# A change to a kernel

A Trainium2 kernel in raw Bass. Each change is traced through the code before it is run; then its result is given, and at the end why.

## The inputs

From the reference program:

~~~python
D_MODEL = 1024
BATCH = 1
SEQ = 256
DEPTH = 1
CHUNK = 64
Q_BLOCK = 128
SB_HEADS = 8
SB_HEAD_DIM = 64
SB_WIDTH = SB_HEADS * SB_HEAD_DIM
RW_HEADS = 8
RW_HEAD_DIM = 64
RW_WIDTH = RW_HEADS * RW_HEAD_DIM
W_LORA = 64
A_LORA = 64
G_LORA = 128
GN_EPS = RW_HEAD_DIM * 1e-5
N_BRANCH = 2
SB_COLS = 3 * SB_WIDTH
RW_COLS = 3 * RW_WIDTH + W_LORA + A_LORA + G_LORA
GATE_COLS = N_BRANCH * D_MODEL
IN_COLS = SB_COLS + RW_COLS + GATE_COLS
D_FF = ((8 * D_MODEL + 3 * 256 - 1) // (3 * 256)) * 256
RMS_EPS = 1e-6
MEM_LEN = 256
ATT_WIDTH = D_MODEL // 2
HEAD_DIM = 64
N_ATT_HEADS = ATT_WIDTH // HEAD_DIM
CONV_WIDTH = D_MODEL - ATT_WIDTH
CONV_K = 3
DILATED_PATTERNS = ((128, 1), (512, 4), (2048, 16))
N_MEM_HEADS = 4
MEM_HEAD_DIM = D_MODEL // N_MEM_HEADS
D_FF_2 = 4 * D_MODEL
NORM_EPS = 1e-6
NEG_INF = -1e30
IN_COLS_2 = 3 * ATT_WIDTH + 3 * CONV_WIDTH
_drawn_inputs = setup_inputs
def setup_inputs(seed=0):
    out = dict(first_inputs(seed))
    for name, value in second_inputs(seed + 1).items():
        if name != "x":
            out[name + "_2"] = value
    return out
def setup_inputs(seed=0):
    import zlib
    import numpy as np
    out = dict(_drawn_inputs(seed))
    spreads = {}
    factors = {'lnx_b': 4.558,
     'g_mix_2': 6.088,
     'g_attn_out_2': 8.0,
     'g_conv_out_2': 8.0,
     'g_xattn_2': 8.0,
     'g_mem_2': 8.0,
     'g_mlp_2': 7.439,
     'g_final_2': 2.725}
    for name, (base, spread) in spreads.items():
        noise = np.random.default_rng([zlib.crc32(name.encode()), seed]).standard_normal(out[name].shape)
        drawn = base * np.exp(spread * noise) if base else spread * noise
        out[name] = __import__('jax').numpy.asarray(drawn.astype(out[name].dtype))
    for name, factor in factors.items():
        out[name] = (out[name] * factor).astype(out[name].dtype)
    return out
~~~

## The kernel

This version passes the check below. Parts that the changes do not touch are left out, as marked.

~~~python
import concourse.bass as bass
from concourse import mybir
from contextlib import ExitStack
import numpy as np
P = 128
SEQ = 256
NT = SEQ // P
D = 1024
KD = D // P
HW = 512
NPAIR = HW // P
HD = 64
NH = HW // HD
CHUNK = 64
# ... lines 15 to 33 left out
def shape_constants():
# ... lines 35 to 39 left out
        at = sum(x.shape[1] for x in parts[kind])
# ... lines 41 to 43 left out
    same = (i // CHUNK) == (j // CHUNK)
# ... lines 45 to 48 left out
    ci, cj = i % CHUNK, np.arange(CHUNK)[None, :]
    put("incl", (ci <= cj) * 1.0, "f16")
# ... lines 51 to 64 left out
    put("reset", (t % CHUNK != 0) * 1.0, "f16")
    put("gather", np.concatenate([np.arange(NH)[None, :] == 2 * f + i // HD for f in range(NPAIR)], 1) * 1.0)
# ... lines 67 to 70 left out
def block_kernel(nc, A, out, dbg=None):
# ... lines 72 to 79 left out
    with ctx:
        def at(name, kb, shape, dt=f32):
            return nc.alloc_sbuf_tensor_at(name, shape, dt, offset=BASE + int(kb * KB))
        sems = {}
        def sem(name):
            if name not in sems:
                sems[name] = ctx.enter_context(nc.semaphore(name))
            return sems[name]
# ... lines 88 to 99 left out
        W = 109
        gates = at("gates", W, [P, 16, SEQ])
        sboh = at("sboh", W + 16, [P, NPAIR, SEQ], f32r)
        sbol = at("sbol", W + 20, [P, NPAIR, SEQ], f32r)
# ... lines 104 to 113 left out
        krs = at("krs", W + 94, [NH, SEQ])
# ... lines 115 to 129 left out
        XT = at("XT", W + 54, [P, 2, NH, HD])
        Tm = at("Tm", W + 58, [P, 2, NH, HD])
        TT = at("TT", W + 62, [P, 2, NH, HD])
        Gm = at("Gm", W + 66, [P, 2, NH, HD])
        at_ = at("a_tok", W + 94, [P, NT, HW])
        AK = at("AK", XR, [P, 2, NH, HD])
        vt_ = at("v_tok", W + 46, [P, NT, HW])
        WT = at("WT", W + 54, [P, 2, NT, NPAIR, HD])
        AV = at("AV", W + 66, [P, 2, NH, HD])
        U0 = at("U0", W + 58, [P, 2, NH, HD])
        kt_ = at("k_tok", XR, [P, NT, HW])
        RK = at("RK", W + 66, [P, 2, NH, HD])
        bt_ = at("b_tok", W + 94, [P, NT, HW])
        RB = at("RB", W + 62, [P, 2, NH, HD])
        St = at("St", W + 74, [P, 4, NPAIR, HD])
        dS = at("dS", W + 70, [P, NPAIR, HD])
        yT = at("yT", A0, [P, NPAIR, SEQ])
        Uc = at("Uc", A0 + 4, [P, 2, NH, HD])
        yc = at("yc", A0 + 8, [P, NPAIR, SEQ])
        yq = at("yq", W + 42, [P, NPAIR, P])
        bon = at("bon", XR, [P, NPAIR, SEQ])
        rkk = at("rkk", W + 78, [P, NPAIR, SEQ])
        grs = at("grs", W + 36, [NH, SEQ])
        rwoh = at("rwoh", W + 32, [P, NPAIR, SEQ], f32r)
        rwol = at("rwol", W + 50, [P, NPAIR, SEQ], f32r)
        mh = at("mh", A0, [P, KD, SEQ], f32r)
        ml = at("ml", A0 + 8, [P, KD, SEQ], f32r)
        gmix = at("gmix", W + 38, [P, D])
        gffn = at("gffn", W + 42, [P, D])
        gfin = at("gfin", W + 46, [P, D])
        tmp = at("tmp", W + 16, [P, NT, D])
        junk = at("junk", W + 54, [P, D])
# ... lines 162 to 211 left out
        PS = ctx.enter_context(nc.psum_tensor("PS", [P, 8 * 512], f32))
        def bank(b):
            return PS[:, b * 512:(b + 1) * 512]
# ... lines 215 to 217 left out
        def tiles(banks):
            a, b = banks
            return PS[:].rearrange("p (b h t) -> p b h t", b=8, h=2)[:, a:b + 1:b - a]
        def C(name):
            a, b = CCOL[name]
            return cst[:, a:b]
# ... lines 224 to 253 left out
        U_SO = [cols_unit(A["w_sb_out"][0], 512 * c, 512) for c in range(2)]
# ... lines 255 to 282 left out
        FILL2 = U_CV + U_KM[2:]
        raw_loaded = [sem(f"raw_loaded{i}") for i in range(RING)]
        FF_BODY, FF_TURNS = 2, (FF_CHUNKS - 3) // 2
        FF2_BODY, FF2_TURNS = 6, (FF2_CHUNKS - 4) // 6
        FF_STEP, FF2_STEP = 3 * FF_BODY, 2 * FF2_BODY
        FF_FIRST, FF2_FIRST = U_F["g", 2], U_M["u", 2]
        VM_BANKS = (0, 1, 4, 5)
        MLP_BANKS = ((2, 3), (0, 1))
# ... lines 291 to 296 stand in the diff
        def from_bank(b):
            return lambda f: (b + f // 2, f % 2)
        def with_next(f):
            return f // 2 * 2 + 1
        def alone_last(f):
            return (0, 1, 2, 3, 7, 6, 6, 7)[f]
        def paired(f):
            return 2 + f // 2, f % 2
# ... lines 305 to 361 left out
        @block.tensor
        def _(pe):
            def mm(o, l, r, start, stop, **kw):
                return nc.tensor.matmul(o, l, r, start=start, stop=stop, **kw)
            def slot(h):
                return 4 * (h % 2) + h // 2
            def split(u, n, later=0):
                if u not in EARLY:
# ... lines 370 to 376 stand in the diff
                if st and u not in EARLY:
                    for k in range(kt):
                        pe.wait_ge(norm_sem(st, "hi"), nth(st, "hi", k + 1))
                        for f in range(n // P):
                            o = PS[:, b * 512 + f * SEQ:b * 512 + (f + 1) * SEQ]
                            fs = slice(f * P, (f + 1) * P)
                            mm(o, wh[:, k, fs], hi[:, k, :], k == 0 and f == 0, False, skip_group_check=True)
                            mm(o, wl[:, k, fs], hi[:, k, :], False, False, skip_group_check=True)
                        if between and k == 0:
                            between(k)
# ... lines 387 to 392 left out
                if u in EARLY:
                    w = EARLY[u]
                    for part in range(UNIT // w):
                        ks = range(part * w // n, (part + 1) * w // n)
                        if between:
                            between(part)
# ... lines 399 to 409 left out
                        if (part + 1) * w < UNIT:
                            pe.wait_ge(sem(f"part_split{u}"), part + 1)
                        else:
                            pe.wait_ge(sem("unit_split"), u + 1)
                        for k in ks:
                            for f in range(n // P):
                                last = mm(PS[:, b * 512 + f * SEQ:b * 512 + (f + 1) * SEQ], wl[:, k, f * P:(f + 1) * P], hi[:, k, :],
                                          False, k == kt - 1, skip_group_check=True)
# ... lines 418 to 424 stand in the diff
                        fs = slice(f * P, (f + 1) * P)
                        mm(o, wh[:, k, fs], hi[:, k, :], k == 0, False)
                        mm(o, wh[:, k, fs], lo[:, k, :], False, False)
                        last = mm(o, wl[:, k, fs], hi[:, k, :], False, k == kt - 1)
                    if between and f < n // P - 1:
                        between(f)
                last.then_inc(sem("units_used"), 1)
            def by_feature_wide(u, both, banks, later=0, before=None, between=None, amidst=None, first=None):
                n = units[u][1]
                wh, wl = split(u, n, later)
                for f in range(2):
# ... lines 436 to 438 left out
                    o = bank(banks[f])
                    for k in range(KD):
                        if amidst:
                            amidst(f, k)
# ... lines 443 to 445 left out
                    if f == 0:
                        if first:
                            last.then_inc(sem(first), 1)
                        if between:
                            between()
                last.then_inc(sem("units_used"), 1)
            def by_token(u, hi, lo, k0, b, first, end, later=0, between=None):
# ... lines 453 to 460 left out
                for k, t, c in steps:
                    ts = slice(t * P, (t + 1) * P)
                    o = bank(b[t * nc_ + c] if isinstance(b, tuple) else b + t * nc_ + c)
# ... lines 464 to 467 left out
                    if end and k == kt - 1 and (t, c) != (NT - 1, nc_ - 1):
                        last.then_inc(sem("part_done"), 1)
                        if between:
                            between(t, c)
                last.then_inc(sem("units_used"), 1)
            def turn_in(st, src, t, f, place):
                b, c = place(f)
                o = b * 512 + c * SEQ + t * P
                last = nc.tensor.transpose(PS[:, o:o + P], src[:, t, f * P:(f + 1) * P], C("ident"))
# ... lines 477 to 486 left out
            def keys_around(st, u):
                def amidst(f, k):
# ... lines 489 to 493 left out
                by_feature_wide(u, memhl, KM_BANKS, amidst=amidst)
            def early_rows(st):
                def between(t, c):
# ... lines 497 to 503 left out
                return between
# ... lines 505 to 548 left out
            def gather_squares(f, k):
# ... lines 550 to 556 left out
                last = mm(PS[0:NH, 4 * 512:4 * 512 + SEQ], C("gather")[:, NH * j:NH * (j + 1)], kq[:, j, :], j == 0, j == NPAIR - 1)
                if j == NPAIR - 1:
                    last.then_inc(sem("kk_ss"), 1)
            def spread_norms(f, k):
# ... lines 561 to 565 left out
                last = mm(PS[:, 4 * 512 + j * SEQ:4 * 512 + (j + 1) * SEQ], C("spread")[0:NH, j * P:(j + 1) * P], krs[:], True, True)
                if j == NPAIR - 1:
                    last.then_inc(sem("kk_spread"), 1)
            for i, u in enumerate(U_RW):
                if i >= 3:
                    pe.wait_ge(sem("out_evac"), i - 2)
                by_feature(u, xh, xl, RW_BANK[i], None if i else "n1", amid_first(i), 0, gather_squares if i == 5 else None)
            for i, u in enumerate(U_QK):
# ... lines 574 to 577 left out
                by_feature_wide(u, xhl, QK_BANKS[i % 2], amidst=None if i else spread_norms)
            for i, u in enumerate(U_V):
                by_token(u, xh, xl, 4 * i, 2, i == 0, i == 1)
                if i == 0:
# ... lines 582 to 587 left out
                    for j in range(NPAIR):
                        last = mm(PS[:, 6 * 512 + j * SEQ:6 * 512 + (j + 1) * SEQ], C("blockones"), rkk[:, j, :], True, True)
# ... lines 590 to 594 left out
            def tokens(src, j0, done, crossed=False):
                for tt in range(NT):
                    for j in range(NPAIR):
                        if crossed and tt == 1:
                            for c in range(2):
                                last = mm(PS[half(1 - c), (2 + tt) * 512 + j * P:(2 + tt) * 512 + (j + 1) * P],
                                          src[:, j0 + j, P + c * CHUNK:P + (c + 1) * CHUNK], C("ident"), True, True)
                            continue
                        last = nc.tensor.transpose(PS[:, (2 + tt) * 512 + j * P:(2 + tt) * 512 + (j + 1) * P],
                                                   src[:, j0 + j, tt * P:(tt + 1) * P], C("ident"))
                last.then_inc(sem(done), 1)
            def pairs(l, r, done, b=2, crossed=False):
                for tt in range(NT):
                    for j in range(NPAIR):
                        for c in range(2):
                            ts = slice(tt * P + c * CHUNK, tt * P + (c + 1) * CHUNK)
# ... lines 611 to 617 left out
            def out_of(lhs, rhs):
                for s_ in range(NH):
                    for c, tt in TURN:
                        yield c, tt, s_, half(c ^ tt), 2 + c, lhs(c, tt, s_), rhs(c, tt, s_)
            def back_to(lhs, rhs):
                for s_ in range(NH):
# ... lines 624 to 638 left out
            def turned(v):
                n = HD // 2
                for c, tt, s_, h, b, l, r in out_of(lambda c, tt, s_: Tm[half(c), c ^ tt, s_, :],
                                                    lambda c, tt, s_: halves(C("ident")[half(c), half(c)], v, 1)):
# ... lines 643 to 654 left out
            def before(i):
                if i == 1:
                    pe.wait_ge(sem("pair_ready"), 3)
# ... lines 658 to 688 left out
            def behind(i):
                if i == 0:
                    pe.wait_ge(sem("pair_ready"), 1)
                    pairs(eX, kk, "pair_mm")
                elif i < 6:
                    join(i)
                    if i in (2, 3):
                        pe.wait_ge(sem("pair_ready"), 4)
                        pe.wait_ge(sem("tok_ready"), i - 1)
                        for j in range(NPAIR):
                            last = nc.tensor.transpose(PS[:, 7 * 512 + j * P:7 * 512 + (j + 1) * P],
                                                       rw[:, 8 + j, (i - 2) * P:(i - 1) * P], C("ident"))
                        last.then_inc(sem("tok_T"), 1)
                elif i == 6:
                    pe.wait_ge(sem("tt_ready"), 6)
                    for tt in range(NT):
                        for h in range(NH):
# ... lines 706 to 711 left out
                else:
                    pe.wait_ge(sem("tok_ready"), 4)
                    tokens(kk, 0, "tok_T")
                    pe.wait_ge(sem("pair_ready"), 5)
# ... lines 716 to 718 left out
            def gate_unit(i):
# ... lines 720 to 724 left out
                by_feature_wide(U_G[i], xhl, (0, 1), between=lambda: amid(i))
                behind(i)
            for p_ in range(NPAIR):
# ... lines 728 to 749 left out
                if p_ == 0:
                    pe.wait_ge(sem("pair_ready"), 4)
# ... lines 752 to 761 left out
            def state_part(g):
                tt, c, x = place(g)
                pe.wait_ge(sem("state"), g)
                for j in range(NPAIR):
                    for e in range(2):
                        o = e * 512 + j * HD
                        last = mm(PS[half(c), o:o + HD], WT[half(e), x, tt, j, :], St[half(e), g, j, :], True, True)
                last.then_inc(sem("u_mm"), 1)
            def state_values(g):
                tt, c, x = place(g)
                for j in range(NPAIR):
                    for e in range(2):
                        o = (2 + g % 2) * 512 + j * HD
                        mm(PS[half(e), o:o + HD], kt_[half(c), tt, head(2 * j + e)], vt_[half(c), tt, head(2 * j + e)], j == 0, False,
                           skip_group_check=True)
            def state_rest(g):
                tt, c, x = place(g)
                u = Uc if g else U0
                if g:
                    pe.wait_ge(sem("u_ready"), g)
                for j in range(NPAIR):
                    for e in range(2):
                        o = (2 + g % 2) * 512 + j * HD
                        last = mm(PS[half(e), o:o + HD], bt_[half(c), tt, head(2 * j + e)], u[half(c), x, 4 * e + j, :], False,
# ... lines 786 to 792 stand in the diff
                    for j in range(NPAIR):
                        for e in range(2):
                            last = mm(y_at(tt, c, e, j), vt_[half(c), tt, head(2 * j + e)], RK[half(c), c ^ tt, 4 * e + j, :],
                                      j == 0, False, skip_group_check=True)
                last.then_inc(sem("y_values"), 1)
            def y_state(g):
                tt, c, x = place(g)
                pe.wait_ge(sem("y_values"), tt + 1)
                for j in range(NPAIR):
                    for e in range(2):
                        last = mm(y_at(tt, c, e, j), St[half(e), g, j, :], eP[half(e), j, g * CHUNK:(g + 1) * CHUNK], False, False,
                                  skip_group_check=True)
                last.then_inc(sem("y_states"), 1)
            def y_rest(g):
                tt, c, x = place(g)
                u = Uc if g else U0
                if g:
                    pe.wait_ge(sem("y_states"), g)
                for j in range(NPAIR):
                    for e in range(2):
                        last = mm(y_at(tt, c, e, j), u[half(c), x, 4 * e + j, :], RB[half(c), x, 4 * e + j, :], False,
                                  j == NPAIR - 1, skip_group_check=True)
                last.then_inc(sem("y_mm"), 1)
            def y_sum(tt):
                pe.wait_ge(sem("y_evac"), tt + 1)
                for j in range(NPAIR):
                    last = mm(PS[:, (5 - tt) * 512 + j * P:(5 - tt) * 512 + (j + 1) * P], C("blockones"), yT[:, j, tt * P:(tt + 1) * P], True, True)
                last.then_inc(sem("y_sum"), 1)
            def y_squares(tt):
                pe.wait_ge(sem("y_sq"), tt + 1)
                for j in range(NPAIR):
                    last = mm(PS[0:NH, (5 - tt) * 512:(5 - tt) * 512 + P], C("gather")[:, NH * j:NH * (j + 1)], yq[:, j, :], j == 0, j == NPAIR - 1)
                last.then_inc(sem("y_ss"), 1)
            def y_spread(tt):
                pe.wait_ge(sem("y_rs"), tt + 1)
                for j in range(NPAIR):
                    last = mm(PS[:, (5 - tt) * 512 + j * P:(5 - tt) * 512 + (j + 1) * P], C("spread")[0:NH, j * P:(j + 1) * P],
                              grs[:, tt * P:(tt + 1) * P], True, True)
                last.then_inc(sem("y_spread"), 1)
# ... lines 832 to 869 stand in the diff
                by_feature(U_RO[i], rwoh, rwol, 2 * i)
            for i, u in enumerate(U_O):
                pe.wait_ge(sem("merged"), i // 2 + 1)
                by_token(u, mh, ml, 2 * i, 4, i == 0, i == 3)
                if i == 1:
                    pe.wait_ge(sem("merge_sum"), 2)
                    transpose_in("mem", mem, 0, lambda t, c: pe.wait_ge(sem("mem_loaded"), 16))
            pe.wait_ge(norm_sem("mem", "xT"), nth("mem", "xT", KD))
            keys_around("n2", U_KM[0])
            def ffn(i, n=0):
                later = FF_STEP * n
                if i < FF_CHUNKS:
                    if i == 0:
                        by_feature(U_F["g", i], xh, xl, 6, "n2")
                        scale_row("n2", 4)
                        by_feature(U_F["u", i], xh, xl, 7)
# ... lines 886 to 905 left out
            for i, u in enumerate(U_QK2):
                if i == 0:
                    by_feature(u, xh, xl, 6, "n3")
# ... lines 909 to 927 left out
            def dilated_turn(p_):
# ... lines 929 to 931 left out
                for e in range(2):
                    for c in range(3):
                        o = (2 + e) * 512 + c * P
                        last = nc.tensor.transpose(PS[:, o:o + P], dp[:, e, c * P:(c + 1) * P], C("ident"))
# ... lines 936 to 949 left out
            def sum_rows(src, n, b):
                pe.wait_ge(sem("c_sq"), n)
                for j in range(NPAIR):
                    last = mm(PS[:, b * 512:b * 512 + SEQ], C("ones"), src(j), j == 0, j == NPAIR - 1)
# ... lines 954 to 982 left out
            for i in range(2):
                if i == 0:
                    by_feature(U_QM[i], xh, xl, 2, "n4", lambda k: last_rows("n4"))
# ... lines 986 to 997 left out
            def weights_T(h):
# ... lines 999 to 1001 left out
                for mt in range(NT):
                    for t in range(NT):
                        b = (4 + h % 2) * 512 + mt * SEQ + t * P
                        last = nc.tensor.transpose(PS[:, b:b + P], mp[h % 2][:, t, mt * P:(mt + 1) * P], C("ident"))
# ... lines 1006 to 1038 left out
            def mlp(i, n=0):
                later = FF2_STEP * n
                if i < FF2_CHUNKS:
                    if i >= 2:
                        pe.wait_ge(sem("mlp_out"), i - 1 + FF2_BODY * n)
                    if i == 0:
                        by_feature(U_M["u", i], xh, xl, 2, "n5", lambda k: last_rows("n5"))
# ... lines 1046 to 1059 left out
        def _(pool):
# ... lines 1061 to 1064 left out
            def wide(name):
                return M(name).unsqueeze(1).broadcast_to([P, 2 * NH, HD])
            pool.wait_ge(sem("pair_ready"), 2)
            nc.gpsimd.tensor_tensor(flat(TT), flat(TT), wide("eye"), ALU.add).then_inc(sem("tt_ready"), 1)
            pool.wait_ge(sem("pair_ready"), 3)
# ... lines 1070 to 1074 left out
        def _(act):
            chain = [0]
            def A_(o, i, f, **kw):
                return nc.scalar.activation(o, i, f, **kw)
# ... lines 1079 to 1082 left out
            def second_halves(dst, banks):
                return A_(dst, tiles(banks)[:, :, 1], ACT.Copy)
            def hi(u, n=0, step=0):
# ... lines 1086 to 1090 left out
                A_(whi[u % RING][:], raw[u % RING][:], ACT.Copy).then_inc(sem("hi_done"), 1)
# ... lines 1092 to 1094 left out
            def part_ready(base, u, t, c):
                if (t, c) == (NT - 1, 1):
                    act.wait_ge(sem("units_used"), u + 1)
                else:
                    act.wait_ge(sem("part_done"), base + 2 * t + c + 1)
            def deviation_halves(st, src, ready):
                c = NORM[st]
                for t in range(NT):
                    ready(t, 0)
                    A_(junk[:, 0:512], src(t, 0), ACT.Square, accum_out=col(c + t)).then_inc(norm_sem(st, "sq"), 1)
# ... lines 1105 to 1107 left out
                    A_(junk[:, 512:D], src(t, 1), ACT.Square, accum_out=col(c + 4 + t)).then_inc(norm_sem(st, "sq"), 1)
                    act.wait_ge(norm_sem(st, "sq"), nth(st, "sq", 2 * t + 2))
                    A_(col(c + 2 + t), col(c + 4 + t), ACT.Sqrt, scale=1.0 / D, bias=col(SQ2 + t)).then_inc(norm_sem(st, "sd"), 1)
            def squares(st, src, t):
                if t:
                    act.wait_ge(norm_sem(st, "sq"), nth(st, "sq", t))
                A_(junk[:], src, ACT.Square, accum_out=col(NORM[st] + t)).then_inc(norm_sem(st, "sq"), 1)
# ... lines 1115 to 1118 left out
            def row_out(st, dst, b, n=SEQ):
                act.wait_ge(norm_sem(st, "row"), nth(st, "row", 1))
                A_(dst, PS[:, b * 512:b * 512 + n], ACT.Copy).then_inc(norm_sem(st, "rs"), 1)
            def round_T(st, g, dst, f0, fs, place, last_of):
                for f in fs:
                    act.wait_ge(norm_sem(st, "T"), nth(st, "T", last_of(f) + 1))
                    b, c = place(f)
                    A_(dst[:, f0 + f, :], PS[:, b * 512 + c * SEQ:b * 512 + (c + 1) * SEQ], ACT.Copy, scale=par_col(g, f)) \
                        .then_inc(norm_sem(st, "hi"), 1)
            act.dma_start(cst[:, 0:P], A["consts"][:, 0:P]).then_inc(sem("ident_loaded"), 16)
            act.dma_start(par[:], A["params"]).then_inc(sem("par_loaded"), 16)
            nc.scalar.preload_act_table_set("sqrt_and_others")
            act.wait_ge(sem("eps_set"), 1)
            act.wait_ge(sem("par_loaded"), 16)
            def hi_part(u, q):
                w = EARLY[u]
                whole = (q + 1) * w == UNIT
                A_(whi[u][:, q * w:(q + 1) * w], raw[u][:, q * w:(q + 1) * w], ACT.Copy) \
# ... lines 1137 to 1152 left out
            nc.scalar.preload_act_table_set("sigmoid_and_others")
            for i, u in enumerate(U_RW):
# ... lines 1155 to 1169 left out
                if i == 5:
                    act.wait_ge(sem("kk_ss"), 1)
                    A_(krs[:], PS[0:NH, 4 * 512:4 * 512 + SEQ], ACT.Sqrt).then_inc(sem("kk_sd"), 1)
            nc.scalar.preload_act_table_set("natural_log_exp_and_others")
# ... lines 1174 to 1180 left out
            A_(tri_r[:], C("tri"), ACT.Copy)
            A_(ones_r[:], C("ones"), ACT.Copy)
# ... lines 1183 to 1189 left out
            for j in range(NPAIR):
                A_(rw[:, j, :], PS[:, 4 * 512 + j * SEQ:4 * 512 + (j + 1) * SEQ], ACT.Copy, scale=par_col("lnx_w", j))
            for j in range(2):
                last = A_(rw[:, 4 + 2 * j:6 + 2 * j, :], bank(4 + j).rearrange("p (j t) -> p j t", j=2), ACT.Copy)
# ... lines 1194 to 1196 left out
            for t in range(NT):
                A_(sv[:, t, :], bank(2 + t), ACT.Copy, scale=col(NORM["n1"] + 4 + t)).then_inc(sem("sv_ready"), 1)
            def bank_pair(dst, given, n_, done):
# ... lines 1200 to 1202 left out
                for n in range(2):
                    last = A_(flat[:, 512 * n:512 * n + 512], bank(2 + n), ACT.Copy)
                last.then_inc(sem(done), 1)
            def values_tile(tt):
                act.wait_ge(sem("tok_T"), 2 + tt)
                A_(vt_[:, tt, :], bank(7), ACT.Copy).then_inc(sem("tok_ready"), 1)
            def gate_sigmoid(c):
                act.wait_ge(sem("out_evac"), 13 + 2 * c)
                for f in range(4 * c, 4 * c + 4):
                    last = A_(gates[:, f, :], gates[:, f, :], ACT.Sigmoid, bias=par_col("b_gate", f))
                last.then_inc(sem("gates_ready"), 1)
# ... lines 1214 to 1216 left out
            for p_ in range(NPAIR):
# ... lines 1218 to 1228 left out
                A_(lfh[:], st2[:], ACT.Copy).then_inc(sem("sb_hi"), 1)
# ... lines 1230 to 1241 left out
                    act.wait_ge(sem("pair_values"), p_)
                A_(st4[:], st3[:], ACT.Exp).then_inc(sem("pair_weights"), 1)
                hi(U_G[2 * p_] + RING)
                if p_ == 3:
                    bank_pair(kt_, "tok_T", 4, "tok_ready")
                    nc.scalar.preload_act_table_set("sigmoid_and_others")
                    gate_sigmoid(0)
                gate_second(2 * p_ + 1)
                if p_ == 1:
# ... lines 1251 to 1261 stand in the diff
            def y_root(tt):
                act.wait_ge(sem("y_ss"), tt + 1)
                A_(grs[:, tt * P:(tt + 1) * P], PS[0:NH, (5 - tt) * 512:(5 - tt) * 512 + P], ACT.Sqrt, scale=1.0 / HD,
                   bias=small[0:NH, GEPS:GEPS + 1]).then_inc(sem("y_sd"), 1)
            def y_round(tt):
                act.wait_ge(sem("y_done"), tt + 1)
                A_(rwoh[:, :, tt * P:(tt + 1) * P], yc[:, :, tt * P:(tt + 1) * P], ACT.Copy).then_inc(sem("rwo_hi"), 1)
            def y_out(tt):
                for c in range(2):
# ... lines 1271 to 1286 stand in the diff
            for u in U_SO:
                hi(u + RING)
            for i, u in enumerate(U_RO):
                act.wait_ge(sem("merge_sum"), i + 1)
                A_(mh[:, 4 * i:4 * i + 4, :], gates[:, 4 * i:4 * i + 4, :], ACT.Copy).then_inc(sem("merged_hi"), 1)
                hi(u + RING)
            act.wait_ge(sem("mem_loaded"), 16)
            for t in range(NT):
# ... lines 1295 to 1302 left out
            def post(st, base, u, b):
                deviation_halves(st, lambda t, c: bank(b + 2 * t + c), lambda t, c: part_ready(base, u, t, c))
# ... lines 1305 to 1320 left out
            def ffn(i, n=0):
# ... lines 1322 to 1336 left out
                if i == FF_CHUNKS - 1:
                    nc.scalar.preload_act_table_set("sqrt_and_others")
# ... lines 1339 to 1341 left out
                A_(fh[i % 2][:].rearrange("p f t -> p (f t)"), fb[i % 2][:], ACT.Copy).then_inc(sem("ff_hi"), 1)
# ... lines 1343 to 1362 left out
            nc.scalar.preload_act_table_set("exp_and_others")
# ... lines 1364 to 1372 left out
            def fill_second(i):
                for f in range(2):
# ... lines 1375 to 1378 left out
                    A_(fill_tile(i, f), bank(f)[:, SEQ:], ACT.Copy).then_inc(sem("second"), 1)
            dilated_exp(0)
            after(U_V2[1])
            for t in range(NT):
                A_(v2[:, t, :], bank(2 + t), ACT.Copy, scale=col(NORM["n3"] + 4 + t)).then_inc(sem("v2_ready"), 1)
            for p_ in range(NPAIR):
# ... lines 1385 to 1393 left out
                A_(dq[:], PS[:, 2 * 512:4 * 512].rearrange("p (e n) -> p e n", e=2)[:, :, 0:384], ACT.Copy).then_inc(sem("d_q"), 1)
                fill_second(2 * p_ + 1)
            hi(FILL2[NH - 1] + RING)
            nc.scalar.preload_act_table_set("sqrt_and_others")
# ... lines 1398 to 1400 left out
            def half_round(n, src):
                for j in range(NPAIR):
                    act.wait_ge(sem("half_n"), NPAIR * n + j + 1)
                    A_(m2h[:, NPAIR * n + j, :], src[:, j, :], ACT.Copy).then_inc(sem("half_hi"), 1)
            act.wait_ge(sem("pair_values"), NPAIR + NPAIR)
            A_(an[:].rearrange("p j t -> p (j t)"), PS[:, 6 * 512:8 * 512], ACT.Square).then_inc(sem("c_sq"), 1)
# ... lines 1407 to 1409 left out
            A_(cv[:, 1], cv[:, 0], ACT.Square).then_inc(sem("c_sq"), 1)
# ... lines 1411 to 1413 left out
            def values_evac(t):
                for c in range(2):
                    part_ready(PART_VM, U_VM[3], t, c)
                    A_(vm[:, t, c * 512:(c + 1) * 512], bank(VM_BANKS[2 * t + c]), ACT.Copy, scale=col(NORM["mem"] + 4 + t)) \
# ... lines 1418 to 1423 left out
            nc.scalar.preload_act_table_set("sqrt_and_others")
# ... lines 1425 to 1437 left out
            def weights_evac(h):
# ... lines 1439 to 1441 left out
                A_(mq[h % 2][:].rearrange("p m t -> p (m t)"), bank(4 + h % 2), ACT.Copy).then_inc(sem("m_q"), 1)
            def outputs_hi(h):
                act.wait_ge(sem("m_o"), h + 1)
                A_(omh[:, 2 * h:2 * h + 2, :], bank(6 + h % 2).rearrange("p (e t) -> p e t", e=2), ACT.Copy) \
                    .then_inc(sem("om_hi"), 1)
            hi(U_QM[0] + RING)
            nc.scalar.preload_act_table_set("exp_and_others")
            def queries_second(i):
                for f in range(2):
# ... lines 1451 to 1454 left out
                    A_(qm[:, 2 * i + f, :], bank(f)[:, SEQ:], ACT.Copy).then_inc(sem("second"), 1)
# ... lines 1456 to 1471 left out
            nc.scalar.preload_act_table_set("sqrt_and_others")
# ... lines 1473 to 1479 left out
            def mlp(i, n=0):
# ... lines 1481 to 1490 left out
                A_(fh[i % 2][:].rearrange("p f t -> p (f t)"), fa[i % 2][:], ACT.Square).then_inc(sem("mlp_hi"), 1)
# ... lines 1492 to 1505 left out
            A_(xn[:, 1, 0:512], xn[:, 1, 0:512], ACT.Copy, scale=col(NORM["fin"] + 5)).then_inc(sem("result_act"), 1)
# ... lines 1507 to 1510 left out
        def _(dve):
# ... lines 1512 to 1523 left out
            def summed(dst, banks):
                return V.tensor_tensor(dst, tiles(banks)[:, :, 0], dst, ALU.add)
            def inverse(st):
# ... lines 1527 to 1529 left out
                for t in range(NT):
                    last = V.tensor_scalar(dg[st][:, t, :], C("ident"), col(c + 4 + t), None, ALU.mult)
# ... lines 1532 to 1534 left out
            def two(b):
                return bank(b).rearrange("p (f t) -> p f t", f=2)
            def rest_T(st, g, hi_, lo_, f0, fs, place, last_of):
                for f in fs:
                    dve.wait_ge(norm_sem(st, "hi"), nth(st, "hi", last_of(f) + 1))
# ... lines 1540 to 1625 left out
            V.tensor_copy(dec[:], eP[:].rearrange("p j (g c) -> p j g c", c=CHUNK)[:, :, :, CHUNK - 1])
# ... lines 1627 to 1637 left out
            for j in range(2):
                last = V.tensor_tensor(bon[:, 2 * j:2 * j + 2, :], bank(6 + j).rearrange("p (j t) -> p j t", j=2),
# ... lines 1640 to 1648 left out
            def pair_out(dst, mask, n_, b=2):
                dve.wait_ge(sem("pair_mm"), n_)
                m = M(mask).unsqueeze(1).unsqueeze(1).broadcast_to([P, 2, NPAIR, HD])
                for e in range(2):
                    last = V.tensor_tensor(dst[:, :, NPAIR * e:NPAIR * (e + 1), :],
                                           bank(b + e).rearrange("p (x j t) -> p x j t", x=2, j=NPAIR), m, ALU.mult)
                last.then_inc(sem("pair_ready"), 1)
            def lower_out(v):
# ... lines 1657 to 1659 left out
                if v > 1:
                    dve.wait_ge(sem("turn_mm"), v - 1)
                    for x in range(2):
                        last = V.tensor_copy(halves(TT[:, x].rearrange("p s t -> p (s t)"), v - 1, 1),
                                             bank(2 + x)[:, 256:512].rearrange("p (a b) -> p a b", b=2 ** (v - 1)))
# ... lines 1665 to 1667 left out
                m = M(f"level{n}").rearrange("p (a b) -> p a b", b=2 * n)[:, :, 0:n].unsqueeze(1).broadcast_to([P, NH, HD // (2 * n), n])
                for x in range(2):
                    last = V.tensor_tensor(Gm[:, x].rearrange("p s (a b) -> p s a b", b=2 * n)[:, :, :, 0:n],
                                           bank(2 + x)[:, 0:256].rearrange("p (s a b) -> p s a b", s=NH, b=n), m, ALU.mult)
                last.then_inc(sem("g_ready"), 1)
            def joined(v):
                dve.wait_ge(sem("join_mm"), v)
                for x in range(2):
                    part = halves(Tm[:, x].rearrange("p s t -> p (s t)"), v, 0)
                    last = V.tensor_tensor(part, part, bank(2 + x)[:, 0:256].rearrange("p (a b) -> p a b", b=2 ** v), ALU.add)
                last.then_inc(sem("t_ready"), 1)
            def gate_unit(i):
# ... lines 1680 to 1683 left out
                elif i == 7:
                    pair_out(RK, "incl", 5, 4)
                if i == 1:
                    pair_out(AK, "strict", 4, 6)
# ... lines 1688 to 1694 left out
                if i == 0:
                    pair_out(Tm, "level1", 3)
# ... lines 1697 to 1700 left out
            for p_ in range(NPAIR):
                z = PS[:, 4 * 512:6 * 512].rearrange("p (e n) -> p e n", e=2)[:, :, 0:384]
                if p_ == 0:
                    pair_out(XT, "strict", 1)
# ... lines 1705 to 1709 left out
                if p_ == 0:
                    pair_out(TT, "above1", 2, 6)
# ... lines 1712 to 1715 left out
                V.scalar_tensor_tensor(out=st3[:], in0=z, scalar=0.0, in1=C("sb_add").unsqueeze(1).broadcast_to([P, 2, 384]),
# ... lines 1717 to 1722 left out
            def state(g):
                dve.wait_ge(sem("ds_mm"), g + 1)
                new = bank(2 + g % 2)[:, 0:NPAIR * HD].rearrange("p (j t) -> p j t", j=NPAIR)
                if g:
                    link(V.tensor_tensor(dS[:], new, St[:, g], ALU.add))
                V.tensor_tensor(St[:, g + 1], dS[:] if g else new, decay(g), ALU.mult).then_inc(sem("state"), 1)
            def tokens_u(g):
                tt, c, x = place(g)
                r = slice(HD * c, HD * c + HD)
                dve.wait_ge(sem("u_mm"), g)
                dve.wait_ge(sem("chunk_ready"), 3)
                V.tensor_tensor(Uc[r, x].rearrange("p (e j) t -> p e (j t)", e=2),
                                PS[r, 0:1024].rearrange("p (e n) -> p e n", e=2)[:, :, 0:NPAIR * HD],
                                U0[r, x].rearrange("p (e j) t -> p e (j t)", e=2), ALU.add).then_inc(sem("u_ready"), 1)
            def y_center(tt):
                dve.wait_ge(sem("y_sum"), tt + 1)
                t = slice(tt * P, (tt + 1) * P)
                V.scalar_tensor_tensor(out=yc[:, :, t], in0=bank(5 - tt).rearrange("p (j t) -> p j t", j=NPAIR), scalar=-1.0 / HD,
                                       in1=yT[:, :, t], op0=ALU.mult, op1=ALU.add).then_inc(sem("yc_ready"), 1)
            def y_inverse(tt):
                dve.wait_ge(sem("y_sd"), tt + 1)
                t = slice(tt * P, (tt + 1) * P)
                V.reciprocal(grs[:, t], grs[:, t]).then_inc(sem("y_rs"), 1)
            def y_scale(tt):
                dve.wait_ge(sem("y_spread"), tt + 1)
                t = slice(tt * P, (tt + 1) * P)
                link(V.tensor_tensor(yc[:, :, t], yc[:, :, t], bank(5 - tt).rearrange("p (j t) -> p j t", j=NPAIR), ALU.mult))
                link(V.tensor_tensor(yc[:, :, t], yc[:, :, t], rw[:, 0:4, t], ALU.mult))
                V.tensor_tensor(yc[:, :, t], yc[:, :, t], rw[:, 4:8, t], ALU.add).then_inc(sem("y_done"), 1)
            def y_rest(tt):
# ... lines 1753 to 1774 stand in the diff
            dve.wait_ge(sem("gates_ready"), 4)
            def gate(i, u, base):
# ... lines 1777 to 1783 stand in the diff
            lo(U_SO[0] + RING)
            gate(1, U_SO[1], 0).then_inc(sem("merge_a"), 1)
            lo(U_SO[1] + RING)
            for i, u in enumerate(U_RO):
                link(gate(i, u, 8))
                V.tensor_tensor(gates[:, 4 * i:4 * i + 4, :], gates[:, 4 * i:4 * i + 4, :], gates[:, 8 + 4 * i:12 + 4 * i, :], ALU.add) \
                    .then_inc(sem("merge_sum"), 1)
                dve.wait_ge(sem("merged_hi"), i + 1)
                V.tensor_tensor(ml[:, 4 * i:4 * i + 4, :], gates[:, 4 * i:4 * i + 4, :], mh[:, 4 * i:4 * i + 4, :].bitcast(f32),
# ... lines 1793 to 1799 left out
            def part_ready(base, u, t, c):
                if (t, c) == (NT - 1, 1):
                    dve.wait_ge(sem("units_used"), u + 1)
                else:
                    dve.wait_ge(sem("part_done"), base + 2 * t + c + 1)
            def post(st, gain, loaded, b, then):
# ... lines 1806 to 1808 left out
                for t in range(NT):
                    for c in range(2):
                        h = slice(512 * c, 512 * c + 512)
                        dve.wait_ge(norm_sem(st, "sq"), nth(st, "sq", 2 * t + c + 1))
                        V.tensor_tensor(tmp[:, t, h], bank(b + 2 * t + c), gain[:, h], ALU.mult).then_inc(norm_sem(st, "y"), 1)
# ... lines 1814 to 1827 left out
            def residual(base, u, b, then):
                for t in range(NT):
                    for c in range(2):
                        h = slice(512 * c, 512 * c + 512)
                        part_ready(base, u, t, c)
                        V.tensor_tensor(xres[:, t, h], xres[:, t, h], bank(b + 2 * t + c), ALU.add).then_inc(norm_sem(then, "x"), 1)
# ... lines 1834 to 1912 left out
            def fill_evac(i, f):
                dst = cv[:, i // 2, 2 * (i % 2) + f, :] if i < 6 else km[:, 2 * (i - 4) + f, :]
                dve.wait_ge(sem("second"), halved("fill", 2 * i + f + 1))
                V.tensor_tensor(dst, bank(f)[:, 0:SEQ], dst, ALU.add).then_inc(sem("summed"), 1)
# ... lines 1917 to 1920 left out
            def dilated_max(p_):
# ... lines 1922 to 1925 left out
                V.scalar_tensor_tensor(out=dz[:], in0=z, scalar=HD ** -0.5, in1=C("dil").unsqueeze(1).broadcast_to([P, 2, 384]),
# ... lines 1927 to 1952 left out
            lo(FILL2[NH - 1] + RING)
# ... lines 1954 to 1991 left out
            def mem_queries(i):
# ... lines 1993 to 1996 left out
                for f in range(2):
                    dst = qm[:, 2 * i + f, :]
                    dve.wait_ge(sem("second"), halved("qm", 2 * i + f - 1))
                    V.tensor_tensor(dst, bank(f)[:, 0:SEQ], dst, ALU.add).then_inc(sem("summed"), 1)
# ... lines 2001 to 2004 left out
            def head_max(h):
                dve.wait_ge(sem("m_z"), h + 1)
                link(V.tensor_reduce(out=col(MMX + 2 * h, 2), in_=bank(2 + h % 2).rearrange("p (t m) -> p t m", t=2), axis=AX.X,
# ... lines 2008 to 2015 left out
            def outputs_rest(h):
                dve.wait_ge(sem("om_hi"), h + 1)
                V.tensor_tensor(oml[:, 2 * h:2 * h + 2, :], bank(6 + h % 2).rearrange("p (e t) -> p e t", e=2),
# ... lines 2019 to 2090 left out
def kernel(**inputs):
# ... lines 2092 to 2101 left out
    for name, a in given.items():
        arrays[f"in_{name}_dram"] = a
        A[name] = nc.dram_tensor(f"in_{name}_dram", a.shape, _mybir.dt.from_np(a.dtype), kind="ExternalInput").ap()
# ... lines 2105 to 2108 left out
~~~

## The check

Each version is built for the chip and then run in the instruction-level simulator with its race detector on. The run must end, and the outputs must be finite and agree with the reference within bounds. A version can fail by a data race, a semaphore race, a deadlock, NaN or inf, wrong values, a read of memory that it has not written, or a refusal by the build. The simulator fills memory that was never written with NaN and refuses most reads of bytes that still belong to an earlier tile.

## Change 1, to the kernel above

~~~diff
--- before.py
+++ after.py
@@ -291,6 +291,8 @@
         QK_BANKS = ((6, 7), (0, 1))
         QK2_BANKS = (None, (2, 3), (6, 7), (0, 1))
         KM_BANKS = (0, 1)
+        Y_BANKS = ((4, 5), (4, 7))
+        SO_BANKS = ((6, 1), (2, 3))
         RW_BANK = [(0, 1, 3)[i % 3] for i in range(len(U_RW))]
         EARLY = {0: UNIT // 4, 1: UNIT // 2}
         block = ctx.enter_context(nc.Block())
@@ -370,7 +372,7 @@
                     pe.wait_ge(sem("unit_split"), u + 1 + later)
                 return (whi[u % RING][:].rearrange("p (k n) -> p k n", n=n),
                         wlo[u % RING][:].rearrange("p (k n) -> p k n", n=n))
-            def by_feature(u, hi, lo, b, st=None, between=None, later=0, amidst=None):
+            def by_feature(u, hi, lo, b, st=None, between=None, later=0, amidst=None, banks=None):
                 n = units[u][1]
                 kt = UNIT // n
                 wh, wl = split(u, n, later)
@@ -418,7 +420,7 @@
                     last.then_inc(sem("units_used"), 1)
                     return
                 for f in range(n // P):
-                    o = PS[:, b * 512 + f * SEQ:b * 512 + (f + 1) * SEQ]
+                    o = bank(banks[f // 2] if banks else b + f // 2)[:, f % 2 * SEQ:(f % 2 + 1) * SEQ]
                     for k in range(kt):
                         if amidst:
                             amidst(f, k)
@@ -786,7 +788,7 @@
                                   j == NPAIR - 1, skip_group_check=True)
                 last.then_inc(sem("ds_mm"), 1)
             def y_at(tt, c, e, j):
-                o = ((4, 6)[tt] + c) * 512 + j * CHUNK
+                o = Y_BANKS[tt][c] * 512 + j * CHUNK
                 return PS[half(e), o:o + CHUNK]
             def y_values(tt):
                 for c in range(2):
@@ -832,38 +834,45 @@
             pe.wait_ge(sem("tok_ready"), 5)
             state_values(0)
             state_rest(0)
-            state_values(1)
+            pe.wait_ge(sem("pair_ready"), 6)
+            y_values(0)
             pe.wait_ge(sem("summed"), halved("gate", 8))
             state_part(1)
-            pe.wait_ge(sem("pair_ready"), 6)
-            y_values(0)
-            state_rest(1)
-            y_state(1)
-            y_rest(0)
-            y_rest(1)
-            state_part(2)
-            state_values(2)
+            state_values(1)
+            def steps_first(f, k):
+                if (f, k) == (0, 2):
+                    state_rest(1)
+                    y_state(1)
+                    y_rest(0)
+                    y_rest(1)
+                    state_part(2)
+                    state_values(2)
+                if (f, k) == (1, 0):
+                    state_rest(2)
+                    pe.wait_ge(sem("y_evac"), 1)
+                    y_values(1)
+                    y_state(2)
+                    y_rest(2)
+                    state_part(3)
+                if (f, k) == (1, 2):
+                    y_state(3)
+                    pe.wait_ge(sem("u_ready"), 3)
+                    y_rest(3)
+                    y_sum(0)
+                if (f, k) == (2, 0):
+                    y_sum(1)
+                if (f, k) == (3, 0):
+                    y_squares(0)
+            def steps_second(f, k):
+                if (f, k) == (0, 0):
+                    y_spread(0)
+                if (f, k) == (0, 2):
+                    y_squares(1)
+                if (f, k) == (1, 2):
+                    y_spread(1)
             pe.wait_ge(sem("sb_evac"), 4)
-            y_values(1)
-            state_rest(2)
-            y_state(2)
-            y_sum(0)
-            y_rest(2)
-            state_part(3)
-            y_state(3)
-            y_squares(0)
-            pe.wait_ge(sem("u_ready"), 3)
-            y_rest(3)
-            def gn_first(f):
-                if f == 0:
-                    y_spread(0)
-                    y_sum(1)
-                if f == 1:
-                    y_squares(1)
-                if f == 2:
-                    y_spread(1)
-            by_feature(U_SO[0], sboh, sbol, 0, None, gn_first)
-            by_feature(U_SO[1], sboh, sbol, 2)
+            by_feature(U_SO[0], sboh, sbol, 0, amidst=steps_first, banks=SO_BANKS[0])
+            by_feature(U_SO[1], sboh, sbol, 2, amidst=steps_second)
             pe.wait_ge(sem("rwo"), NT)
             for i in range(2):
                 pe.wait_ge(sem("merge_a"), i + 1)
@@ -1251,11 +1260,11 @@
                     values_tile(1)
                 if p_ == 3:
                     bank_pair(bt_, "tok_T", 5, "tok_ready")
-                    gate_sigmoid(1)
-            gate_sigmoid(2)
             act.wait_ge(sem("pair_values"), NPAIR)
             for j in range(2):
                 A_(sboh[:, 2 * j:2 * j + 2, :], bank(6 + j).rearrange("p (f t) -> p f t", f=2), ACT.Copy).then_inc(sem("sbo_hi"), 1)
+            for c in range(1, 4):
+                gate_sigmoid(c)
             def y_square(tt):
                 act.wait_ge(sem("yc_ready"), tt + 1)
                 A_(yq[:], yc[:, :, tt * P:(tt + 1) * P], ACT.Square).then_inc(sem("y_sq"), 1)
@@ -1271,16 +1280,15 @@
                     g = 2 * tt + c
                     act.wait_ge(sem("y_mm"), g + 1)
                     last = A_(yT[:, :, g * CHUNK:(g + 1) * CHUNK],
-                              bank((4, 6)[tt] + c)[:, 0:NPAIR * HD].rearrange("p (j t) -> p j t", j=NPAIR), ACT.Copy)
+                              bank(Y_BANKS[tt][c])[:, 0:NPAIR * HD].rearrange("p (j t) -> p j t", j=NPAIR), ACT.Copy)
                 last.then_inc(sem("y_evac"), 1)
-            gate_sigmoid(3)
             y_out(0)
+            y_out(1)
+            nc.scalar.preload_act_table_set("sqrt_and_others")
             y_square(0)
-            nc.scalar.preload_act_table_set("sqrt_and_others")
+            y_square(1)
             y_root(0)
             hi(U_G[NH - 1] + RING)
-            y_out(1)
-            y_square(1)
             y_root(1)
             y_round(0)
             y_round(1)
@@ -1753,22 +1761,24 @@
                 dve.wait_ge(sem("rwo_hi"), tt + 1)
                 t = slice(tt * P, (tt + 1) * P)
                 V.tensor_tensor(rwol[:, :, t], yc[:, :, t], rwoh[:, :, t].bitcast(f32), ALU.subtract).then_inc(sem("rwo"), 1)
-            pair_out(RB, "incl", 6, 4)
-            state(0)
-            tokens_u(1)
-            for j in range(2):
+            def sb_rest(j):
                 dve.wait_ge(sem("sbo_hi"), j + 1)
                 V.tensor_tensor(sbol[:, 2 * j:2 * j + 2, :], bank(6 + j).rearrange("p (f t) -> p f t", f=2),
                                 sboh[:, 2 * j:2 * j + 2, :].bitcast(f32), ALU.subtract).then_inc(sem("sb_evac"), 2)
+            pair_out(RB, "incl", 6, 4)
+            sb_rest(0)
+            state(0)
+            sb_rest(1)
+            tokens_u(1)
             state(1)
             tokens_u(2)
             state(2)
+            tokens_u(3)
             y_center(0)
-            tokens_u(3)
+            y_center(1)
             y_inverse(0)
+            y_inverse(1)
             lo(U_G[NH - 1] + RING)
-            y_center(1)
-            y_inverse(1)
             y_scale(0)
             y_scale(1)
             y_rest(0)
@@ -1777,7 +1787,7 @@
                 dve.wait_ge(sem("units_used"), u + 1)
                 for c in range(2):
                     g = gates[:, base + 4 * i + 2 * c:base + 4 * i + 2 * c + 2, :].rearrange("p f t -> p (f t)")
-                    last = V.tensor_tensor(g, bank(2 * i + c), g, ALU.mult)
+                    last = V.tensor_tensor(g, bank(SO_BANKS[i][c] if base == 0 else 2 * i + c), g, ALU.mult)
                 return last
             gate(0, U_SO[0], 0).then_inc(sem("merge_a"), 1)
             y_rest(1)
~~~

### Trace

1. Hunks in order.
 - Constants: adds `Y_BANKS = ((4, 5), (4, 7))` and `SO_BANKS = ((6, 1), (2, 3))`.
 - `by_feature`: gains `banks=`, and `o` becomes a half of the listed bank.
 - `y_at`: tile 1 moves from banks 6, 7 to banks 4, 7.
 - PE tail: the state and y steps move into `steps_first` and `steps_second`, called inside U_SO[0] and U_SO[1]. U_SO[0] outputs go to banks 6 and 1.
 - ACT: `gate_sigmoid` 1 to 3 move behind the sboh copies. `y_out(1)` and `y_square(1)` move ahead of `y_root(0)`.
 - DVE: `sb_rest` is interleaved with the state steps. Both centers come first, then both inverses, then `lo(U_G[NH - 1] + RING)`.
 - `gate`: reads SO_BANKS when base is 0.

2. Loop sizes. `w_sb_out` has 512 rows, so a 512-column unit has kt = 4, and f runs 0 to 3. Every (f, k) pair named in the two callbacks therefore occurs. With `banks=(6, 1)`, f = 0, 1 fill bank 6 and f = 2, 3 fill bank 1. `gate(0, ...)` reads banks 6 and 1, which matches. With base 8 it reads `2 * i + c`, which agrees with U_RO.

3. Are banks 6 and 7 free when U_SO[0] starts? `pe.wait_ge(sem("sb_evac"), 4)` stands ahead of it. Each `sb_rest` adds 2 after its read, and each waits for the ACT copy through `sbo_hi`. That wait covers bank 6 and the later `y_values(1)` in bank 7.

4. Bank 1 also holds `state_part` results. The last is `state_part(3)` at (1, 0), read by `tokens_u(3)`. The wait `u_ready` 3 at (1, 2) precedes the first bank 1 output at (2, 0). Banks 2 and 3 for U_SO[1]: `state(2)` and `state(1)` precede `tokens_u(3)` on DVE, and `state_part(3)` waits for `state` 3, so their reads are done.

5. Bank 4 is used by tile 0 c = 0, then tile 1 c = 0, then `y_sum(1)`. `y_values(1)` follows `pe.wait_ge(sem("y_evac"), 1)`, whose increment is on the second copy of `y_out(0)`. That copy is issued after the first on ScalarE's strict FIFO queue. `y_sum(1)` waits for `y_evac` 2. Bank 5: `y_sum(0)` waits for `y_evac` 1, and `y_squares(0)` waits for `y_sq` 1, which follows `yc_ready` 1 and so the DVE read. These hold.

6. State chain. `state_values(1)` writes bank 3, `state_rest(1)` waits for `u_ready` 1, and `state_values(2)` reuses bank 2 after `state_part(1)` waited for `state` 1. `state_part(2)` comes after `u_ready` 1, and `state_part(3)` after `u_ready` 2 in `state_rest(2)`. `y_values(0)` keeps its `pair_ready` 6 wait for banks 4 and 5.

7. Can the moved `lo(U_G[NH - 1] + RING)` deadlock? It now stands behind `y_inverse(1)`, which needs `y_sd` 2, `y_ss` 2, and so `y_squares(1)` inside U_SO[1]. If that unit were U_SO[1] itself, `split` would wait for ever. RING's value is in a line left out. The bodies `FF_STEP` = 6 and `FF2_STEP` = 12, with FF2_BODY = 6 where 2 would suffice for a ring of two, suggest RING = 3. If units are consecutive, the unit is then U_RO[0], which PE reaches only later. No cycle can be claimed.

8. The rest of the wait chain: `y_out(0)` needs `y_mm` 2, given at U_SO[0] (0, 2). `y_out(1)` needs `y_rest(3)` at (1, 2). `y_center(1)` needs `y_sum(1)` at (2, 0). `y_squares(0)` at (3, 0) needs `y_sq` 1, given by `y_square(0)`. `y_spread(0)` needs `y_rs` 1, which needs `y_root(0)`, and that needs `y_ss` 1 from (3, 0). Progress is possible.

9. Buffer `yq` is `at("yq", W + 42, [P, NPAIR, P])`, one token tile wide. `y_square(tt)` writes all of it: `A_(yq[:], yc[:, :, ...], ACT.Square)`. `y_squares(tt)` reads all of it as `yq[:, j, :]`. What keeps the second write behind the first read? Before the change, ACT ran `y_root(0)` between the two squares, and its `act.wait_ge(sem("y_ss"), 1)` is met only when PE has finished reading `yq`.

10. Now `y_square(1)` directly follows `y_square(0)`. Its only wait is `act.wait_ge(sem("yc_ready"), tt + 1)`, value 2. That comes from `y_center(1)`, which needs `y_sum` 2, raised at U_SO[0] (2, 0). PE reads `yq` in `y_squares(0)` only at (3, 0), behind another pass of f = 2 matmuls. `yc_ready` 2 thus says nothing about that read, and PE waits only for `y_sq` 1, which `y_square(0)` already meets.

11. Could an indirect chain order them? `y_square(1)` depends on `y_center(1)`, on `y_sum(1)`, and on PE work before (2, 0); `y_squares(0)` comes after it. None of these contains the read. In the other direction, `y_squares(0)` does not wait for `y_sq` 2. The ACT write and the PE read of `yq` are unordered. By the time PE reaches (3, 0), tile 1's squares may already be there or be half written, so tile 0's variance would be wrong as well.

12. Remaining places. `yc` tiles are disjoint by t. `grs` halves are disjoint, and `y_inverse` follows `y_sd`. `y_root(1)` reads bank 4 after `y_ss` 2. The sqrt table preload now stands ahead of Square and Sqrt, and the sigmoids are all before it. The operands stay legal.

13. Weighing. The bank moves are closed by `sb_evac`, `u_ready` 3 and `y_evac`. The RING question leaves a small chance of a hang. The missing order on `yq` is independent of timing, because no semaphore path joins the write and the read, so the race detector should report it before values are compared. Forecast: a data race on `yq` between `y_square(1)` and `y_squares(0)`.

Verdict before the run: it fails with a data race (chance of passing: 4 in 100).

### Result

The version failed with a data race.

~~~text
RaceCondition: Single-core race (core 0)
WRITE(yq_113) without proper synchronization with prior op READ(yq_113) which is PE instruction #1895, but this WRITE is only synchronized with PE instructions through #1882.
Prior Instruction I-2548 :  PE Matmult wait:S[y_sq]>=1 out=[dt.float32@PS_set+2560:[[4096, 8], [1, 128]]] in=[dt.float32@yq_113_set:[[512, 128], [1, 128]], dt.float32@cst_58_set+1280:[[1824, 128], [1, 8]]] start_tensor_calc=True stop_tensor_calc=False tile_size=(128, 32) tile_position=(0, 0) 
Current Instruction I-5643 : ACT Activation wait:S[yc_ready]>=2 out=[dt.float32@yq_113_set:[[512, 128], [1, 512]]] in=[dt.float32@yc_112_set+128:[[1024, 128], [256, 4], [1, 128]], 0, 1, 0] func=ActivationFunctionType.Square  update:S[y_sq]++1
~~~

## Trying a fix

Steps 9 to 11 found this fault: the current WRITE of `yq`, I-5643 on ACT, is `y_square(1)`, and the prior READ, I-2548 or PE #1895, is in `y_squares(0)`. `yc_ready` 2 synchronizes only through PE #1882. The write has to wait for `y_ss` 1.

~~~diff
--- before.py
+++ after.py
@@ -1287,6 +1287,6 @@
             nc.scalar.preload_act_table_set("sqrt_and_others")
             y_square(0)
+            y_root(0)
             y_square(1)
-            y_root(0)
             hi(U_G[NH - 1] + RING)
             y_root(1)
~~~

`y_root(0)` waits for `y_ss` 1, which the last read of `yq` in `y_squares(0)` raises, so `y_square(1)` behind it on ACT is ordered. That read sits in U_SO[0] and `y_squares(1)` in U_SO[1], so no cycle arises. Both `y_out` calls and both centers stay early. The remaining risk is a hidden fault, such as the late `lo` if RING were 2, or a left-out line about banks; both look unlikely. Chance of passing: 88 in 100.

The patched version passed the check.

The pass confirms that the order on `yq` was what the check lacked; it was not run on a chip. The patch cures the fault and keeps the bank moves, callbacks and early centers. It gives up the adjacent squares, so `y_square(1)` cannot overlap `y_squares(0)`. "The write has to wait" is too strong: a second `yq` tile for tile 1 would also remove the conflict. The 2 KB from W + 44 to W + 46, where `v_tok` begins, would hold it if they are free at that time, which the lines left out may rule out. The remark on RING guesses at left-out lines.

## Why change 1 failed

The rule, from the message and the Trainium skill's "Trainium Architecture — The Big Picture", is that engines are ordered only by semaphores. Before the change `y_root(0)` stood between the squares on ACT, and its `act.wait_ge(sem("y_ss"), 1)` held back the second write. In the failing version a chip could replace tile 0's squares before PE reads them; not run.

The trace in hindsight. The forecast was right, and steps 9 to 11 decided it; their numbers hold when recounted. Step 1 is wrong in one detail: `gate_sigmoid(3)` already stood behind the sboh copies before the change, so only `gate_sigmoid` 1 and 2 move behind them; the forecast does not rest on it. Step 7 rested on a guess about RING, whose line is left out. The patched version keeps the moved `lo(U_G[NH - 1] + RING)` and ends its run, so that hang does not occur. It also keeps the bank moves and the callbacks, so its pass agrees with what steps 3 to 6 and 8 say of them.

To carry over. When a reorder makes two writes of one scratch buffer adjacent on an engine, look at the waits of the instruction that used to stand between them: one may have been the only order between the other engine's read and the second write.
